# A change to a kernel

A Trainium2 kernel in raw Bass. Each change is traced through the code before it is run; then its result is given, and at the end why.

## The inputs

From the reference program:

~~~python
D_MODEL = 1024
BATCH = 1
SEQ = 256
DEPTH = 2
GRID_W = 64
CTX_LEN = 256
N_MIXERS = 4
Q_BLOCK = 128
ROPE_BASE = 10000.0
EPS = 1e-6
ADA_CHUNKS = 6
RET_HEADS = 4
RET_DK = D_MODEL // RET_HEADS
RET_DV = 2 * RET_DK
RET_CHUNK = 128
DIFF_HEADS = 8
DIFF_DH = D_MODEL // (2 * DIFF_HEADS)
DIFF_DV = 2 * DIFF_DH
NA_HEADS = 16
NA_DH = D_MODEL // NA_HEADS
NA_WIN_H = 8
NA_WIN_W = 16
MLA_HEADS = 16
MLA_Q_RANK = 256
MLA_KV_RANK = 128
MLA_NOPE = 64
MLA_ROPE = 32
MLA_V = 64
MLA_QK = MLA_NOPE + MLA_ROPE
FFN_HIDDEN = -(-8 * D_MODEL // (3 * 256)) * 256
N_MIXERS_2 = 2
D_FF = 4 * D_MODEL
CONV_WIDTH = 31
CONV_DIM = D_MODEL
MLSTM_INNER = 2 * D_MODEL
MLSTM_HEADS = 4
MLSTM_HEAD_DIM = MLSTM_INNER // MLSTM_HEADS
QKV_CONV_WIDTH = 5
CHUNK = 128
N_A = (DEPTH + 1) // 2
N_B = DEPTH // 2
ALPHA = (2 * DEPTH) ** 0.25
BETA = (8 * DEPTH) ** -0.25
LN_EPS = 1e-5
_drawn_inputs = setup_inputs
def setup_inputs(seed=0):
    out = dict(first_inputs(seed))
    for name, value in second_inputs(seed + 1).items():
        if name != "x":
            out[name + "_2"] = value
    return out
def setup_inputs(seed=0):
    import zlib
    import numpy as np
    out = dict(_drawn_inputs(seed))
    spreads = {}
    factors = {'ret_norm_g': 8.0,
     'diff_q_norm_g': 8.0,
     'diff_k_norm_g': 8.0,
     'diff_lambda': 8.0,
     'diff_subln_g': 24.052,
     'ada_b_2': 2.995,
     'conv_b_pw1_2': 8.0,
     'conv_b_dw_2': 8.0,
     'conv_ln_g_2': 35.719,
     'conv_ln_b_2': 41.824,
     'conv_b_pw2_2': 22.635,
     'ml_b_conv_2': 8.0,
     'ml_b_o_2': 26.115,
     'ml_gn_g_2': 28.546,
     'ml_skip_2': 28.586}
    for name, (base, spread) in spreads.items():
        noise = np.random.default_rng([zlib.crc32(name.encode()), seed]).standard_normal(out[name].shape)
        drawn = base * np.exp(spread * noise) if base else spread * noise
        out[name] = __import__('jax').numpy.asarray(drawn.astype(out[name].dtype))
    for name, factor in factors.items():
        out[name] = (out[name] * factor).astype(out[name].dtype)
    return out
~~~

## The kernel

This version passes the check below. Parts that the changes do not touch are left out, as marked.

~~~python
import math
from contextlib import ExitStack
import numpy as np
import concourse.bass as bass
from concourse import mybir
P = 128
D = 1024
LAT = 256
CTX = 256
TOK = LAT + CTX
DC = D // P
GRID_W = 64
RET_HEADS, RET_DK, RET_DV = 4, 256, 512
DIFF_HEADS, DIFF_DH, DIFF_DV = 8, 64, 128
# ... lines 15 to 17 left out
CONV_W, CONV_ROWS = 31, LAT // GRID_W
POOL_TAPS, TAP_RING = 11, 5
PE_TAPS = 5
DVE_TAPS = CONV_W - POOL_TAPS - PE_TAPS
# ... lines 22 to 34 left out
EPS, LN_EPS = 1e-6, 1e-5
ADA_TILES = 48
PHASES = [("ret_qk", 16), ("ret_v", 16), ("ret_g", 16), ("ret_out", 16), ("ffn0_in", 44), ("ffn0_out", 22),
# ... lines 38 to 42 left out
FIRST = {}
# ... lines 44 to 48 left out
COUNT = dict(PHASES)
# ... lines 50 to 60 left out
SLOTS = 4
LOOKAHEAD = SLOTS - 1
ADA_FIRST = 16
ADA_VECTOR = 11
VEC_LAYOUT = [("ret_norm_g", 16), ("diff_q_g", 1), ("diff_k_g", 1), ("subln_g", 1), ("ada_b", 4 * ADA_TILES),
# ... lines 66 to 72 stand in the diff
    VEC[_name] = _n
    _n += _count
N_VEC = _n
def program(nc, weights, ada, c_rows_d, x_t, ctx2_t, vecs_d, consts_d, ret_rope_d, ret_decay_d, diff_tab_d, lam_d,
# ... lines 77 to 82 left out
    MUL, ADD, SUB, MAX, MIN = ALU.mult, ALU.add, ALU.subtract, ALU.max, ALU.min
    ctx = ExitStack()
    with ctx:
# ... lines 86 to 88 left out
        K = 1024
# ... lines 90 to 92 left out
        X = at("x_res", [P, DC, TOK], 48 * K)
        H_AT, ARENA, TMP_AT, CONST_AT = 64 * K, 96 * K, 192 * K, 202 * K
        HHI = at("h_hi", [P, DC, TOK], H_AT, F32R)
        HLO = at("h_lo", [P, DC, TOK], H_AT + 16 * K, F32R)
        TMP = at("tmp", [P, 2560], TMP_AT)
        IDENT = at("ident", [P, P], CONST_AT)
# ... lines 99 to 105 stand in the diff
        def ada_area(name, offset):
            return (at(f"ada_junk_{name}", [P, 1024], offset), at(f"ada_ring_{name}", [P, 2, 1024], offset + 4 * K),
# ... lines 108 to 111 left out
        AREA_B, AREA_E, AREA_F = (ada_area("b", H_AT), ada_area("e", ARENA + 44 * K), ada_area("f", ARENA + 64 * K))
# ... lines 113 to 123 left out
        RSTAT = at("ret_stat", [P, 32], H_AT + 30 * K)
# ... lines 125 to 131 left out
        DQ = at("diff_q", [P, 8, LAT], ARENA)
        DK = at("diff_k", [P, 8, TOK], ARENA + 8 * K)
# ... lines 134 to 148 left out
        DCOL = at("diff_col", [P, 64], ARENA + 88 * K)
        CIN = at("conv_in", [P, 8, CONV_IN], ARENA)
        CTAP = at("conv_taps", [P, TAP_RING, CONV_OUT], ARENA + 20 * K)
        CACC = at("conv_acc", [P, 4, CONV_OUT], ARENA + 48 * K)
        CACCP = at("conv_acc_pool", [P, 2, CONV_OUT], ARENA + 58 * K)
        CZ = at("conv_z", [P, 8, TOK], ARENA + 32 * K)
# ... lines 155 to 193 left out
        PS = [ctx.enter_context(nc.psum_tensor(f"bank{i}", [P, 512], F32)) for i in range(8)]
        sems = {}
        def S(name):
            if name not in sems:
                sems[name] = ctx.enter_context(nc.semaphore(name))
            return sems[name]
        raw_full = [S(f"raw_full{s}") for s in range(SLOTS)]
        ada_full = [S(f"ada_full{s}") for s in range(2)]
        def vec(name, c=0, n=1):
            return VECS[:, VEC[name] + c:VEC[name] + c + n]
        def mod(layer, chunk, c, stream):
            a = layer * 2 * ADA_TILES + (chunk * DC + c) * 2 + stream
            return MOD[:, a:a + 1]
        STREAMS = ((0, slice(0, LAT)), (1, slice(LAT, TOK)))
        def streams(T):
            return STREAMS[:T // LAT]
        def tmp(i, n=512):
            return TMP[:, 512 * i:512 * i + n]
        def hbuf(c, n=512):
            return tmp((0, 1, 3, 4)[c % 4], n)
# ... lines 214 to 226 left out
        def bank_ready(eng, ph, o, group=0):
# ... lines 228 to 241 left out
        def _(sp):
# ... lines 243 to 253 left out
            def rows_and_ada(g, layer, area):
                first = 0 if layer < 2 else 2
# ... lines 256 to 259 left out
            def load_phase(ph, n_ada=0, g0=0, area=None, goes_on=False, at_tile=0):
# ... lines 261 to 265 left out
                def step(t, s, with_ada):
# ... lines 267 to 269 left out
                    if with_ada:
                        sp.wait_ge(S("ada_used"), t + (g0 + 1))
# ... lines 272 to 288 left out
            sp.dma_start(x_spill, X[:, :, :]).then_inc(S("stored"), 16)
            sp.wait_ge(S("stored"), 32)
            sp.wait_ge(S("raw_done"), 2 * DC)
# ... lines 292 to 297 left out
            sp.dma_start(X[:, :, :], x_spill).then_inc(S("x_back"), 16)
# ... lines 299 to 315 left out
            sp.dma_start(out_d, X[:, :, 0:LAT]).then_inc(S("stored"), 16)
            sp.wait_ge(S("stored"), 48)
        @block.gpsimd
        def _(pool):
            pool.dma_start(VECS[:, :], vecs_d).then_inc(S("vecs_in"), 16)
            pool.dma_start(X[:, :, :], x_t).then_inc(S("x_in"), 16)
# ... lines 322 to 348 stand in the diff
                pool.wait_ge(S("dqk_rot"), u + 1)
# ... lines 350 to 352 left out
            for h in range(DIFF_HEADS):
# ... lines 354 to 365 stand in the diff
                acc = CACCP[:, p % 2, :]
                for j in range(1, POOL_TAPS):
                    n = POOL_TAPS * p + j
                    pool.wait_ge(S("tap_done"), n + 1)
                    first = CTAP[:, (n - 1) % TAP_RING, :] if j == 1 else acc
                    own(pool.tensor_tensor(acc, first, CTAP[:, n % TAP_RING, :], ADD))
            def relu_lo(j, T):
                for n in range(2):
                    def tile(t, i, s, done=16 * (2 * j + n)):
                        pool.wait_ge(S("m_sq_done"), t + (done + 1))
                        pool.wait_ge(S("m_hi_done"), t + (done + 1))
# ... lines 377 to 385 stand in the diff
            pool.wait_ge(S("z_spilled"), 16)
# ... lines 387 to 393 left out
            pool.wait_ge(S("tile_done"), FIRST["ml_k"] + COUNT["ml_k"])
# ... lines 395 to 409 left out
            for c in range(MLC):
# ... lines 411 to 417 stand in the diff
            mm = nc.tensor.matmul
# ... lines 419 to 424 left out
            def gemm_rows(ph, T, m, free, body=8, granted=0, upd0=None, before=None, after=None):
                g0, kinds = FIRST[ph], len(free)
                for name in free:
                    pe.sem_inc(S(name), 8 // kinds)
                def tile(t, i, s):
                    slot, bank = (g0 + s) % SLOTS, s % 8
                    pe.wait_ge(S("w_lo_done"), t + (g0 + 1))
# ... lines 432 to 438 left out
                for s in range(LOOKAHEAD):
                    pe.wait_ge(S("w_lo_done"), g0 + s + 1)
                    pe.wait_ge(S(free[s % kinds]), granted + s // kinds + 1)
                if upd0 is not None:
                    pe.wait_ge(S("x_upd"), upd0 + LOOKAHEAD)
                for k in range(DC):
                    pe.wait_ge(S("h_lo_done"), m * DC + k + 1)
# ... lines 446 to 465 left out
            def gemm_cols(ph, T, hi, lo, ready, ready_base, bank_left=None):
                g0, n = FIRST[ph], COUNT[ph]
                for k in range(n):
                    slot = (g0 + k) % SLOTS
                    pe.wait_ge(S("w_lo_done"), g0 + k + 1)
                    pe.wait_ge(S(ready), ready_base + k + 1)
# ... lines 472 to 479 left out
            def gemm_tokens(ph, group, n_k, hi, lo, n_t, bank0, first_wait):
                g0 = FIRST[ph] + group * n_k
                for k in range(n_k):
                    slot = (g0 + k) % SLOTS
                    pe.wait_ge(S("w_lo_done"), g0 + k + 1)
                    for t in range(n_t):
                        tok = slice(t * P, (t + 1) * P)
                        for half in range(2):
                            if k == 0:
                                first_wait(2 * t + half)
# ... lines 490 to 494 left out
            def square_sums(q, T, bank):
                for c in range(DC):
                    pe.wait_ge(S("sq_done"), q * DC + c + 1)
                    mm(PS[bank][:, 0:T], ONES[:, :], tmp(3 + c % 2, T), start=c == 0, stop=c == DC - 1)\
                        .then_inc(S("sq_used"), 1)
            def feature_sums(z, T, ready, ready_base, bank):
                for c in range(DC):
                    pe.wait_ge(S(ready), ready_base + c + 1)
# ... lines 503 to 507 left out
            for n in range(ADA_VECTOR, ADA_FIRST):
                pe.wait_ge(S(f"ada_first{n // 4}"), 16 * 4)
                col = 2 * (n - ADA_VECTOR)
                for k in range(DC):
# ... lines 512 to 518 stand in the diff
                    if grp == 0:
                        pe.wait_ge(S("qk_free"), 8 + 8 + b + 1)
                    elif b == 0:
# ... lines 522 to 558 left out
            gemm_cols("ret_out", TOK, YHI, YLO, "ret_y_lo_done", 0)
# ... lines 560 to 566 stand in the diff
                fhi, flo = (FHI, FLO) if layer == 0 else (FHI1, FLO1)
                gemm_cols(f"ffn{layer}_out", T, fhi, flo, "f_lo_done", FFN_C * layer)
# ... lines 569 to 575 stand in the diff
                    for a in range(LOOKAHEAD):
                        pe.wait_ge(S("w_lo_done"), g0 + a + 1)
                    for k in range(DC):
                        pe.wait_ge(S("h_lo_done"), 2 * DC + k + 1)
# ... lines 580 to 584 left out
                elif LOOKAHEAD <= t < 16:
                    T = TOK if t < 8 else LAT
                    slot = (g0 + t) % SLOTS
                    pe.wait_ge(S("w_lo_done"), g0 + t + 1)
# ... lines 589 to 605 left out
                if 0 <= u < 16:
# ... lines 607 to 609 left out
                    src = DK[:, u, 0:LAT] if u < 8 else DQ[:, u - 8, :]
                    mm(PS[6 + u % 2][:, 0:LAT], D_ROT, src, start=True, stop=True).then_inc(S("dqk_rot"), 1)
# ... lines 612 to 662 left out
            def conv_taps(t):
# ... lines 664 to 668 left out
                for out0, rows, in0, pitch, n in ((0, CONV_ROWS, 0, ROW_PADDED, GRID_W), (LAT, 1, CONV_CTX, CTX, CTX)):
                    for j in range(PE_TAPS):
                        first = in0 + DVE_TAPS + j
                        last = mm(PS[2 * p % 8][:, out0:out0 + rows * n], CDIAG[:, p % 2, j, :],
                                  CIN[:, p, first:first + rows * pitch].rearrange("p (r w) -> p r w", w=pitch)[:, :, 0:n],
                                  start=j == 0, stop=j == PE_TAPS - 1)
                last.then_inc(S("conv_pe_done"), 1)
            gemm_rows("pw1", TOK, 4, ["pw1_gate_free", "pw1_a_free"], 16, before=conv_bank_left, after=conv_taps)
# ... lines 677 to 688 stand in the diff
                    gemm_cols(f"mlp{j}{half}_out", T, MHI, MLO, "mlp_free", before + 8,
# ... lines 690 to 696 stand in the diff
            gemm_rows("up_z", LAT, 6, ["z_free"])
# ... lines 698 to 727 left out
            def gemm_inner(ph, grp, x_base, kdone):
                g0 = FIRST[ph] + 16 * grp
                for k in range(MLC):
                    slot = (g0 + k) % SLOTS
                    pe.wait_ge(S("w_lo_done"), g0 + k + 1)
# ... lines 733 to 828 left out
        def _(act):
            def f(out, in_, func, **kw):
                return nc.scalar.activation(out, in_, func, **kw)
            own = Chain(act, S("act_own"))
            def hi(n, slot, first=False):
                act.wait_ge(raw_full[slot], raw_full_value(n, slot))
                if not first:
                    act.wait_ge(S("tile_done"), n - LOOKAHEAD)
                f(WHI[:, slot, :], RAW[:, slot, :], ACT.Copy).then_inc(S("w_hi_done"), 1)
            def hi_ahead(ph, t, s):
                n0 = FIRST[ph] + LOOKAHEAD
# ... lines 840 to 858 stand in the diff
                act.wait_ge(S("ls_u"), q + 1)
# ... lines 860 to 862 left out
            f(vec("c_cols", 0, 2 * DC), vec("c_cols", 0, 2 * DC), ACT.Silu).then_inc(S("silu_c_done"), 1)
            f(C_ROWS[:, 0:2, :], C_ROWS[:, 0:2, :], ACT.Silu).then_inc(S("silu_c_done"), 1)
            act.wait_ge(S("x_in"), 16)
            for c in range(DC):
# ... lines 867 to 877 stand in the diff
                hi_ahead("ret_qk", t, t)
# ... lines 879 to 893 left out
            for h in range(RET_HEADS):
# ... lines 895 to 899 left out
                for t in range(4):
                    n = 4 * h + t
                    st = 16 * (t % 2)
                    act.wait_ge(S("ret_var"), n + 1)
                    f(RSTAT[:, st + 9:st + 10], RSTAT[:, st + 8:st + 9], ACT.Sqrt).then_inc(S("ret_std"), 1)
# ... lines 905 to 907 left out
                    f(ON[:, t % 2, :], PS[3 + t][:, :], ACT.Identity, scale=RSTAT[:, st + 10:st + 11],
                      bias=RSTAT[:, st + 11:st + 12]).then_inc(S("on_done"), 1)
            act.wait_ge(S("ret_y_done"), 16)
            for c in range(16):
                f(YHI[:, c, :], RG[:, c, :], ACT.Copy).then_inc(S("ret_y_hi_done"), 1)
# ... lines 913 to 919 stand in the diff
                    hi_ahead(ph, t, s)
                    p = i * 4 + s // 2
                    if s % 2 == 0:
                        act.wait_ge(S("tile_done"), t + (FIRST[ph] + 1))
                        act.wait_ge(S(f"ffn{layer}_g_free"), p + 3)
                        f(tmp(3 + s // 2 % 2, T), PS[s][:, 0:T], ACT.Silu).then_inc(S(f"ffn{layer}_a_free"), 1)
                    else:
                        act.wait_ge(S(f"ffn{layer}_g_free"), p + 5)
                        f(fhi[:, p, 0:T], tmp(s // 2 % 2, T), ACT.Copy).then_inc(S("f_hi_done"), 1)
                tiles(act, COUNT[ph], 8, tile)
# ... lines 930 to 936 stand in the diff
                    hi_ahead("diff_qk", t, t)
# ... lines 938 to 943 left out
                    f(DRAWB[:, t % 4, 0:T], PS[t % 4][:, 0:T], ACT.Copy).then_inc(S("dqk_raw"), 1)
                u = t - 1
                if 0 <= u < 16:
                    T = TOK if u < 8 else LAT
                    act.wait_ge(S("dqk_var"), u + 1)
                    f(DRST[:, u % 2, 0:T], DRST[:, u % 2, 0:T], ACT.Sqrt).then_inc(S("dqk_std"), 1)
            for k in range(8):
                hi_ahead("diff_v", k, k)
            for b in range(1, 8, 2):
                bank_ready(act, "diff_v", b)
                f(DV[:, b // 2, 512:1024], PS[b][:, :], ACT.Copy).then_inc(S("v_free"), 1)
            act.wait_ge(S("lam_dot"), 1)
            f(DCOL[:, 2:4], DCOL[:, 2:4], ACT.Exp).then_inc(S("lam_exp"), 1)
            scale = DIFF_DH ** -0.5
            for u in range(16 + 2):
                if u < 16:
                    for m in range(2):
# ... lines 961 to 964 left out
                        f(DE[:, u % 2, m, :], PS[2 * (u % 2) + m][:, :], ACT.Exp, scale=scale,
                          bias=DCOL[:, col:col + 1], accum_out=DCOL[:, col + 4:col + 5]).then_inc(S("d_exp"), 1)
                a = u - 2
                if 0 <= a < 16:
# ... lines 969 to 971 left out
                    f(DPT[:, a % 2, :], PS[4 + a % 2][:, :], ACT.Copy).then_inc(S("d_pt"), 1)
            for h in range(DIFF_HEADS + 1):
# ... lines 974 to 979 left out
                if 0 <= g:
                    act.wait_ge(S("do_var"), g + 1)
                    f(tmp(1 + g % 2, LAT), tmp(1 + g % 2, LAT), ACT.Sqrt).then_inc(S("do_std"), 1)
            for h in range(DIFF_HEADS):
                act.wait_ge(S("do_norm"), h + 1)
# ... lines 985 to 991 stand in the diff
                f(CZ[:, p, 0:LAT].rearrange("p (r w) -> p r w", w=GRID_W),
                  acc[:, 0:CONV_CTX].rearrange("p (r w) -> p r w", w=ROW_PADDED)[:, :, 0:GRID_W],
                  ACT.Identity, bias=vec("b_dw", p))
                f(CZ[:, p, LAT:TOK], acc[:, CONV_CTX:CONV_CTX + CTX], ACT.Identity, bias=vec("b_dw", p))\
# ... lines 996 to 1003 left out
            for t in range(16):
                p, bank = t // 2, t % 8
# ... lines 1006 to 1011 left out
                else:
                    act.wait_ge(S("pw1_a_free"), 4 + p + 1)
                    for j in range(POOL_TAPS):
# ... lines 1015 to 1019 left out
                        f(CTAP[:, n % TAP_RING, :], CIN[:, p, tap:tap + CONV_OUT], ACT.Copy,
                          scale=vec("w_dw", p * CONV_W + tap)).then_inc(S("tap_done"), 1)
                    if p + 1 < DC:
                        conv_diag(p + 1)
# ... lines 1024 to 1030 stand in the diff
                    act.wait_ge(S("cz_lo_done"), c - 1)
                own(f(tmp(c % 2), CZ[:, c, :], ACT.Silu, scale=vec("conv_ln_g", c), bias=vec("conv_ln_b", c)))
# ... lines 1033 to 1040 stand in the diff
                        hi_ahead(ph, t, s)
                        act.wait_ge(S("tile_done"), t + (FIRST[ph] + 1))
                        act.wait_ge(S("mlp_free"), t + (before + 7))
                        f(tmp(3 + s % 2, T), PS[s][:, 0:T], ACT.Relu).then_inc(S("m_relu_done"), 1)
                        act.wait_ge(S("m_relu_done"), t + (done + 1))
# ... lines 1046 to 1054 stand in the diff
                f(XMHI[:, t, :], PS[s][:, :], ACT.Copy).then_inc(S("up_hi_done"), 1)
            tiles(act, 16, 8, up_x)
            def up_z(t, i, s):
                hi_ahead("up_z", t, s)
                act.wait_ge(S("tile_done"), t + (FIRST["up_z"] + 1))
# ... lines 1060 to 1068 left out
            for c in range(MLC):
# ... lines 1070 to 1072 left out
                f(tmp(c % 2), PS[1 + c % 2][:, :], ACT.Copy).then_inc(S("vt_done"), 1)
# ... lines 1074 to 1079 left out
            for g in range(4):
# ... lines 1081 to 1085 left out
                for n in range(4):
                    t, half = n // 2, n % 2
# ... lines 1088 to 1091 left out
            for k in range(-2, 32):
                if k >= 0:
                    hi_ahead("ml_q", k, k)
                if k + 2 < MLC:
                    f(XMHI[:, k + 2, :], XC[:, k + 2, :], ACT.Copy).then_inc(S("xc_hi_done"), 1)
# ... lines 1097 to 1135 left out
            f(GN_VAR, GN_VAR, ACT.Sqrt).then_inc(S("ret_std"), 1)
            act.wait_ge(S("ret_nmr"), 17)
            for h in range(ML_HEADS):
                z = MH[:, 0, 512 * h:512 * (h + 1)]
                f(z, z, ACT.Identity, scale=GN_RSTD[:, h:h + 1], bias=GN_NMR[:, h:h + 1]).then_inc(S("hn_done"), 1)
            for c in range(MLC):
                act.wait_ge(S("ml_y_raw"), c + 1)
                f(MYHI[:, c, :], tmp(c % 4, LAT), ACT.Copy).then_inc(S("ml_y_hi"), 1)
# ... lines 1144 to 1146 left out
        def _(dve):
            V = nc.vector
            own = Chain(dve, S("dve_own"))
            def lo(n, slot):
                dve.wait_ge(S("w_hi_done"), n + 1)
                V.tensor_tensor(WLO[:, slot, :], RAW[:, slot, :], WHI[:, slot, :].bitcast(F32), SUB)\
                    .then_inc(S("w_lo_done"), 1)
            def lo_ahead(ph, t, s):
                n0 = FIRST[ph] + LOOKAHEAD
                lo(t + n0, (n0 + s) % SLOTS)
# ... lines 1157 to 1162 left out
            def ada_tile(t, i, s, body, g0, area):
                dve.wait_ge(ada_full[s % 2], i * (8 * body) + 16 * ((g0 + s) // 2 + 1))
                if g0 or not isinstance(t, int) or t:
                    dve.wait_ge(S("ada_used"), t + g0)
                ada_product(t + (g0 + ADA_FIRST), area[1][:, s % 2, :], area).then_inc(S("ada_used"), 1)
# ... lines 1168 to 1176 left out
            def weights_only(ph, n_ada=0, g0=0, area=None):
                def both(t, i, s):
                    lo_ahead(ph, t, s)
# ... lines 1180 to 1201 stand in the diff
                for o in range(DC):
                    bank_ready(dve, ph, o)
                    for st, cols in streams(T):
                        last = V.scalar_tensor_tensor(X[:, o, cols], PS[o][:, cols], mod(layer, gate, o, st),
# ... lines 1206 to 1208 left out
            def layer_norm(ln, q, T, z):
                dve.wait_ge(S("ln_sum_done"), ln + 1)
                own(V.tensor_scalar(tmp(2, T), PS[0][:, 0:T], 1.0 / D, None, MUL))
# ... lines 1212 to 1218 stand in the diff
                V.tensor_scalar(u, e, 1.0, None, ADD).then_inc(S("ls_u"), 1)
                dve.wait_ge(S("ls_u"), q + 1)
                own(V.tensor_scalar(t1, u, -1.0, None, ADD))
                own(V.tensor_tensor(e, e, t1, SUB))
# ... lines 1223 to 1227 left out
                own(V.tensor_tensor(out, a, e, SUB))
            dve.wait_ge(S("silu_c_done"), 2)
            for n in range(ADA_VECTOR):
# ... lines 1231 to 1237 stand in the diff
            ada_finish(0, ADA_FIRST)
            dve.wait_ge(S("x_in"), 16)
            modulate(0, TOK, *mods(0, 0))
            dve.wait_ge(S("consts_in"), 48)
            for t in range(16):
                lo_ahead("ret_qk", t, t)
                rot = tmp(4)[:, t % 2 * LAT:(t % 2 + 1) * LAT]
                if t >= 2:
# ... lines 1246 to 1273 left out
            for h in range(RET_HEADS):
# ... lines 1275 to 1287 left out
                for t in range(4):
                    n, st = 4 * h + t, 16 * (t % 2)
# ... lines 1290 to 1298 left out
                    V.scalar_tensor_tensor(RSTAT[:, st + 11:st + 12], RSTAT[:, st + 6:st + 7], -1.0,
                                           RSTAT[:, st + 10:st + 11], MUL, MUL).then_inc(S("ret_nmr"), 1)
# ... lines 1301 to 1311 left out
            weights_only("ret_out", 16, 32, AREA_B)
            dve.wait_ge(S("ada_used"), 48)
# ... lines 1314 to 1320 stand in the diff
                def tile(t, i, s, t0=0):
                    lo_ahead(ph, t + t0, s + t0)
                    if layer == 0:
                        ada_tile(t, i, s, 8, 48 + t0, AREA_G)
                    if s % 2:
# ... lines 1326 to 1328 left out
                        dve.wait_ge(S(f"ffn{layer}_a_free"), p + 5)
                        V.tensor_tensor(raw, PS[s % 8][:, 0:T], tmp(3 + s // 2 % 2, T), MUL)\
                            .then_inc(S(f"ffn{layer}_g_free"), 1)
                        dve.wait_ge(S("f_hi_done"), p + (FFN_C * layer + 1))
                        V.tensor_tensor(flo[:, p, 0:T], raw, fhi[:, p, 0:T].bitcast(F32), SUB)\
                            .then_inc(S("f_lo_done"), 1)
                        dve.wait_ge(S("f_lo_done"), p + (FFN_C * layer + 1))
# ... lines 1336 to 1345 left out
                else:
                    tiles(dve, COUNT[ph], 8, tile)
                    rows_back(5)
                    weights_only("ffn1_out", 6, 114, AREA_E)
                    dve.wait_ge(S("ada_used"), 120)
# ... lines 1351 to 1357 stand in the diff
                    lo_ahead("diff_qk", t, t)
# ... lines 1359 to 1391 left out
            V.reduce_sum(DCOL[:, 3:4], DLAM[:, 128:192], AX.X).then_inc(S("lam_dot"), 1)
# ... lines 1393 to 1396 left out
            scale = DIFF_DH ** -0.5
# ... lines 1398 to 1487 left out
            for c in range(DC):
                V.tensor_tensor(CZ[:, c, :], CZ[:, c, :], tmp(2), MUL).then_inc(S("cz_norm"), 1)
            for c in range(DC):
                dve.wait_ge(S("cz_hi_done"), c + 1)
                V.tensor_tensor(HLO[:, c, :], tmp(c % 2), HHI[:, c, :].bitcast(F32), SUB).then_inc(S("cz_lo_done"), 1)
# ... lines 1493 to 1500 left out
            def norm_x(ln, q, T, g, b, j):
                layer_norm(ln, q, T, X)
                for c in range(DC):
                    last = V.tensor_tensor(X[:, c, 0:T], X[:, c, 0:T], tmp(2, T), MUL)
                own(last)
# ... lines 1506 to 1512 stand in the diff
                f_gain, f_bias = FUSE[:, 0:2 * DC], FUSE[:, 2 * DC:4 * DC]
                a_gain, a_bias = FUSE[:, 4 * DC:5 * DC], FUSE[:, 5 * DC:6 * DC]
                for st in range(2):
                    V.tensor_tensor(f_gain[:, st::2], sc[:, st::2], gain, MUL)
                    V.tensor_tensor(f_bias[:, st::2], sc[:, st::2], bias, MUL)
                V.tensor_scalar(a_gain, gain, ALPHA, None, MUL)
                own(V.tensor_scalar(a_bias, bias, ALPHA, None, MUL))
                own(V.tensor_tensor(f_bias, f_bias, sh, ADD))
# ... lines 1521 to 1536 stand in the diff
                        lo_ahead(ph, t, s)
                        if j == 0:
                            ada_tile(t, i, s, 8, 120 + 32 * n, AREA_F)
# ... lines 1540 to 1545 left out
                    tiles(dve, 16, 8, tile)
# ... lines 1547 to 1562 stand in the diff
            def up_x(t, i, s):
                lo_ahead("up_x", t, s)
# ... lines 1565 to 1571 stand in the diff
                for b in range(0, 8, 2):
# ... lines 1573 to 1791 left out
    return np.stack([a, b], axis=1).reshape(-1, P, 1024)
# ... lines 1793 to 1797 left out
def kernel(**inputs):
# ... lines 1799 to 1805 left out
    def mlp(j):
# ... lines 1807 to 1836 left out
    named = {
        "c_cols": np.stack([a["c"][0].reshape(DC, P).T, a["c_ctx"].reshape(DC, P).T], axis=2).reshape(P, 2 * DC),
        "ret_norm_g": _chunks(a["ret_norm_g"][0]),
        "diff_q_g": np.tile(a["diff_q_norm_g"][0], 2)[:, None],
        "diff_k_g": np.tile(a["diff_k_norm_g"][0], 2)[:, None],
# ... lines 1842 to 1852 left out
        "ln2_g": _chunks(a["ln2_g_2"].reshape(-1)), "ln2_b": _chunks(a["ln2_b_2"].reshape(-1)),
        "ml_b_conv": _chunks(a["ml_b_conv_2"][0]),
        "ml_w_conv": a["ml_w_conv_2"][0].T.reshape(MLC, P, ML_TAPS).transpose(1, 0, 2).reshape(P, -1),
        "gn_g": _chunks(a["ml_gn_g_2"][0]),
# ... lines 1857 to 1862 stand in the diff
    consts, ret_rope, ret_decay, diff_tab, sel = _constants()
    lam = np.broadcast_to(a["diff_lambda"][0].reshape(1, 256), (P, 256))
    b_o = np.broadcast_to(a["ml_b_o_2"][0].reshape(1, 4096), (P, 4096))
# ... lines 1866 to 1878 left out
~~~

## The check

Each version is built for the chip and then run in the instruction-level simulator with its race detector on. The run must end, and the outputs must be finite and agree with the reference within bounds. A version can fail by a data race, a semaphore race, a deadlock, NaN or inf, wrong values, a read of memory that it has not written, or a refusal by the build. The simulator fills memory that was never written with NaN and refuses most reads of bytes that still belong to an earlier tile. The race detector takes semaphore waits and drains, with what follows from them, as order. Queue order serves between TensorE's matmuls and transposes, except in the row-tile case below; on another engine it does not order a compute instruction's write after an earlier compute instruction's read, whatever the distance. It also counts as data races, when nothing orders them, two engines on one PSUM bank and 32-partition quadrant, reads included; two matmuls from different row tiles of one tiling mode into one bank and quadrant; and two Pool instructions in which different Q7 cores both read or both write the same 16 partitions, the cores being counted from each operand's start partition. A wait on an engine's compute instruction covers its earlier compute instructions. Most reads of SBUF or PSUM bytes last written under another tensor's name are refused, padding included.

## Change 1, to the kernel above

~~~diff
--- before.py
+++ after.py
@@ -66,7 +66,7 @@
               ("decay", 8), ("b_pw1", 16), ("w_dw", 8 * CONV_W), ("b_dw", 8), ("conv_ln_g", 8),
               ("conv_ln_b", 8), ("b_pw2", 8), ("ln1_g", 16), ("ln1_b", 16), ("ln2_g", 16), ("ln2_b", 16),
               ("ml_b_conv", 16), ("ml_w_conv", 16 * ML_TAPS), ("gn_g", 16), ("skip", 16), ("b_gate", 1), ("gate_sel", 2 * 36),
-              ("c_cols", 2 * DC)]
+              ("c_cols", 2 * DC), ("eps", 2)]
 VEC = {}
 _n = 0
 for _name, _count in VEC_LAYOUT:
@@ -99,7 +99,7 @@
         ONES = at("ones", [P, P], CONST_AT + 512)
         MOD = at("mod", [P, 4 * 2 * ADA_TILES], CONST_AT + 1024)
         VECS = at("vecs", [P, N_VEC], CONST_AT + 1024 + 1536)
-        FUSE_AT = CONST_AT + 1024 + 1536 + 4 * (N_VEC + N_VEC % 8)
+        FUSE_AT = CONST_AT + 1024 + 1536 + 4 * ((N_VEC + 7) // 8 * 8)
         FUSE = at("fuse", [P, 6 * DC], FUSE_AT)
         CELL = at("cell", [P, 2], FUSE_AT + 6 * DC * 4)
         assert base + FUSE_AT + 6 * DC * 4 + 8 <= nc.sbuf_usable_end
@@ -322,27 +322,19 @@
             pool.dma_start(IDENT[:, :], consts_d[0]).then_inc(S("consts_in"), 16)
             pool.dma_start(ONES[:, :], consts_d[1]).then_inc(S("consts_in"), 16)
             pool.dma_start(ROPE[:, :, :, :], ret_rope_d).then_inc(S("consts_in"), 16)
-            def lo_split(m, T):
-                for c in range(DC):
-                    pool.wait_ge(S("h_hi_done"), m * DC + c + 1)
-                    pool.tensor_tensor(HLO[:, c, 0:T], hbuf(c, T), HHI[:, c, 0:T].bitcast(F32), SUB)\
-                        .then_inc(S("h_lo_done"), 1)
             for n in range(LOOKAHEAD):
                 pool.wait_ge(S("w_hi_done"), n + 1)
                 pool.tensor_tensor(WLO[:, n, :], RAW[:, n, :], WHI[:, n, :].bitcast(F32), SUB)\
                     .then_inc(S("w_lo_done"), 1)
-            lo_split(0, TOK)
             for t in range(16):
                 pool.wait_ge(S("qk_free"), 8 + t + 1)
                 pool.tensor_tensor(QK[:, t, 0:LAT], QK[:, t, 0:LAT], tmp(4)[:, t % 2 * LAT:(t % 2 + 1) * LAT], ADD)\
                     .then_inc(S("qk_rope_done"), 1)
             pool.wait_ge(S("tile_done"), FIRST["ret_g"] + COUNT["ret_g"])
             pool.dma_start(DECAY_E[:, :, :], ret_decay_d).then_inc(S("decay_in"), 16)
-            lo_split(1, TOK)
             pool.wait_ge(S("tile_done"), FIRST["ffn0_out"] + COUNT["ffn0_out"])
             pool.dma_start(DTAB[:, :], diff_tab_d).then_inc(S("diff_tab_in"), 16)
             pool.dma_start(DLAM[:, :], lam_d).then_inc(S("diff_tab_in"), 16)
-            lo_split(2, TOK)
             own = Chain(pool, S("pool_own"))
             for u in range(16):
                 dst = DK[:, u, 0:LAT] if u < 8 else DQ[:, u - 8, :]
@@ -354,12 +346,10 @@
                 pool.wait_ge(S("do_hi_done"), h + 1)
                 pool.tensor_tensor(DOLO[:, h, :], DO[:, h, :], DOHI[:, h, :].bitcast(F32), SUB)\
                     .then_inc(S("do_lo_done"), 1)
-            lo_split(3, LAT)
             pool.wait_ge(S("h_lo_done"), 3 * DC)
             pool.dma_start(X[:, :, LAT:TOK], ctx2_t).then_inc(S("x_in"), 16)
             pool.wait_ge(S("tile_done"), FIRST["ffn1_out"] + COUNT["ffn1_out"])
             own(pool.memset(CIN[:, :, :], 0.0))
-            lo_split(4, TOK)
             for p in range(DC):
                 if p >= 2:
                     pool.wait_ge(S("conv_acc_done"), p - 1)
@@ -377,9 +367,8 @@
                         pool.tensor_tensor(MLO[:, t, 0:T], tmp(s % 2, T), MHI[:, t, 0:T].bitcast(F32), SUB)\
                             .then_inc(S("mlp_free"), 1)
                     tiles(pool, 16, 8, tile)
-            lo_split(5, TOK)
             relu_lo(0, TOK)
-            lo_split(6, TOK)
+            pool.wait_ge(S("h_lo_done"), 7 * DC)
             pool.dma_start(X[:, 0:3, LAT:TOK], w_gate_d).then_inc(S("ml_tables_in"), 16)
             pool.wait_ge(S("z_free"), 8 + MLC)
             pool.dma_start(z_spill, MZ[:, :, :]).then_inc(S("z_spilled"), 16)
@@ -411,7 +400,6 @@
                 pool.wait_ge(S("ml_y_hi"), c + 1)
                 pool.tensor_tensor(MYLO[:, c, :], tmp(c % 4, LAT), MYHI[:, c, :].bitcast(F32), SUB)\
                     .then_inc(S("ml_y_lo"), 1)
-            lo_split(7, LAT)
             relu_lo(1, LAT)
         @block.tensor
         def _(pe):
@@ -512,7 +500,7 @@
                     last = mm(PS[7][:, col:col + 2], ADA_RAW[:, n, k * P:(k + 1) * P], vec("c_cols", 2 * k, 2),
                               start=k == 0, stop=k == DC - 1)
             last.then_inc(S("ada_pe_done"), 1)
-            pe.wait_ge(S("var_done"), 1)
+            pe.wait_ge(S("std_done"), 1)
             gemm_rows("ret_qk", TOK, 0, ["qk_free"], 16)
             for grp in range(2):
                 def rv_free(b, grp=grp):
@@ -560,7 +548,7 @@
             def ffn(layer, T, q, m, xbase, in_free):
                 pe.wait_ge(S("x_upd"), xbase - DC + 1)
                 square_sums(q, T, 0)
-                pe.wait_ge(S("var_done"), q + 1)
+                pe.wait_ge(S("std_done"), q + 1)
                 gemm_rows(f"ffn{layer}_in", T, m, in_free)
                 for name in in_free:
                     pe.wait_ge(S(name), 4 + 22)
@@ -569,7 +557,7 @@
             ffn(0, TOK, 1, 1, 8, ["ffn0_a_free", "ffn0_g_free"])
             pe.wait_ge(S("x_upd"), 16 - DC + 1)
             square_sums(2, TOK, 0)
-            pe.wait_ge(S("var_done"), 3)
+            pe.wait_ge(S("std_done"), 3)
             g0 = FIRST["diff_qk"]
             for t in range(16 + 3):
                 if t == 0:
@@ -677,12 +665,12 @@
             pe.wait_ge(S("pw1_a_free"), 4 + 8)
             feature_sums(CZ, TOK, "conv_z_done", 0, 0)
             square_sums(4, TOK, 1)
-            pe.wait_ge(S("var_done"), 5)
+            pe.wait_ge(S("std_done"), 5)
             gemm_cols("pw2", TOK, HHI, HLO, "cz_lo_done", 0)
             def mlp(j, T, q, m, xbase):
                 feature_sums(X, T, "x_upd", xbase, 0)
                 square_sums(q, T, 1)
-                pe.wait_ge(S("var_done"), q + 1)
+                pe.wait_ge(S("std_done"), q + 1)
                 for n, half in enumerate("ab"):
                     before = 24 * (2 * j + n)
                     gemm_rows(f"mlp{j}{half}_in", T, m, ["mlp_free"], granted=before, upd0=xbase + 8 if n else None)
@@ -690,7 +678,7 @@
                               ("m_relu_done", 16 * (2 * j + n) + 8))
                 feature_sums(X, T, "x_upd", xbase + 16, 0)
                 square_sums(q + 1, T, 1)
-                pe.wait_ge(S("var_done"), q + 2)
+                pe.wait_ge(S("std_done"), q + 2)
             mlp(0, TOK, 5, 5, 32 + 0)
             gemm_rows("up_x", TOK, 6, ["up_free"])
             pe.wait_ge(S("up_free"), 8 + 16)
@@ -840,19 +828,27 @@
                 hi(t + n0, (n0 + s) % SLOTS, first=isinstance(t, int) and t + n0 < SLOTS)
             def weights_only(ph):
                 tiles(act, COUNT[ph], SLOTS, lambda t, i, s: hi_ahead(ph, t, s))
-            def squares(q, T, z, ready, ready_base):
+            def std(q, T, bank, ln=0):
+                act.wait_ge(S("sq_used"), DC * (q + 1))
+                f(tmp(2, T), PS[bank][:, 0:T], ACT.Sqrt, scale=1.0 / D, bias=vec("eps", ln)).then_inc(S("std_done"), 1)
+            def squares(q, T, z, ready, ready_base, bank=0):
                 for c in range(DC):
                     act.wait_ge(S(ready), ready_base + c + 1)
                     if c >= 2:
                         act.wait_ge(S("sq_used"), q * DC + c - 1)
                     f(tmp(3 + c % 2, T), z[:, c, 0:T], ACT.Square).then_inc(S("sq_done"), 1)
                 f(CELL[:, 1:2], ONES[:, 0:1], ACT.Sqrt)
-                act.wait_ge(S("var_done"), q + 1)
-                f(tmp(2, T), tmp(2, T), ACT.Sqrt).then_inc(S("std_done"), 1)
-            def h_hi(m, T):
+                std(q, T, bank, bank)
+            def h_hi(m, T, shift):
                 for c in range(DC):
                     act.wait_ge(S("raw_done"), m * DC + c + 1)
-                    f(HHI[:, c, 0:T], hbuf(c, T), ACT.Copy).then_inc(S("h_hi_done"), 1)
+                    for st, cols in STREAMS[:T // LAT]:
+                        last = f(HHI[:, c, cols], hbuf(c)[:, cols], ACT.Identity, bias=shift(c, st))
+                    last.then_inc(S("h_hi_done"), 1)
+            def shifts(layer, first):
+                return lambda c, st: mod(layer, first, c, st)
+            def fused_shift(c, st):
+                return FUSE[:, 2 * DC + 2 * c + st:2 * DC + 2 * c + st + 1]
             def log_sigmoid(q, a, e, u, l):
                 act.wait_ge(S("ls_abs"), q + 1)
                 f(e, a, ACT.Exp, scale=-1.0).then_inc(S("ls_exp"), 1)
@@ -867,11 +863,10 @@
                 if c >= 2:
                     act.wait_ge(S("sq_used"), c - 1)
                 f(tmp(3 + c % 2), X[:, c, :], ACT.Square).then_inc(S("sq_done"), 1)
-            act.wait_ge(S("var_done"), 1)
-            f(tmp(2), tmp(2), ACT.Sqrt).then_inc(S("std_done"), 1)
+            std(0, TOK, 0)
             for n in range(LOOKAHEAD):
                 hi(n, n, first=True)
-            h_hi(0, TOK)
+            h_hi(0, TOK, shifts(0, 0))
             act.wait_ge(S("c_rows2_in"), 16)
             f(C_ROWS[:, 2:4, :], C_ROWS[:, 2:4, :], ACT.Silu).then_inc(S("silu_c_done"), 1)
             for t in range(16):
@@ -913,7 +908,7 @@
             weights_only("ret_out")
             def ffn(layer, T, q, m, x0):
                 squares(q, T, X, "x_upd", x0)
-                h_hi(m, T)
+                h_hi(m, T, shifts(layer, 3))
                 ph = f"ffn{layer}_in"
                 fhi = FHI if layer == 0 else FHI1
                 def tile(t, i, s):
@@ -930,7 +925,7 @@
                 weights_only(f"ffn{layer}_out")
             ffn(0, TOK, 1, 1, 0)
             squares(2, TOK, X, "x_upd", 8)
-            h_hi(2, TOK)
+            h_hi(2, TOK, shifts(1, 0))
             for t in range(16 + 3):
                 if t < 16:
                     T = TOK if t < 8 else LAT
@@ -985,7 +980,7 @@
                 f(DOHI[:, h, :], DO[:, h, :], ACT.Copy).then_inc(S("do_hi_done"), 1)
             weights_only("diff_out")
             ffn(1, LAT, 3, 3, 16)
-            h_hi(4, TOK)
+            h_hi(4, TOK, shifts(2, 0))
             def conv_z(p):
                 acc = CACC[:, 2 * (p % 2), :]
                 act.wait_ge(S("conv_acc_done"), p + 1)
@@ -1024,7 +1019,7 @@
                     if p:
                         conv_z(p - 1)
             conv_z(DC - 1)
-            squares(4, TOK, CZ, "z_centered", 0)
+            squares(4, TOK, CZ, "z_centered", 0, 1)
             for c in range(DC):
                 act.wait_ge(S("cz_norm"), c + 1)
                 if c >= 2:
@@ -1033,8 +1028,8 @@
                 f(HHI[:, c, :], tmp(c % 2), ACT.Copy).then_inc(S("cz_hi_done"), 1)
             weights_only("pw2")
             def mlp(j, T, q, m, ln):
-                squares(q, T, X, "z_centered", ln * DC)
-                h_hi(m, T)
+                squares(q, T, X, "z_centered", ln * DC, 1)
+                h_hi(m, T, fused_shift)
                 for n, half in enumerate("ab"):
                     ph, before, done = f"mlp{j}{half}_in", 24 * (2 * j + n), 16 * (2 * j + n)
                     def tile(t, i, s):
@@ -1046,9 +1041,9 @@
                         f(MHI[:, t, 0:T], tmp(3 + s % 2, T), ACT.Square).then_inc(S("m_hi_done"), 1)
                     tiles(act, 16, 8, tile)
                     weights_only(f"mlp{j}{half}_out")
-                squares(q + 1, T, X, "z_centered", (ln + 1) * DC)
+                squares(q + 1, T, X, "z_centered", (ln + 1) * DC, 1)
             mlp(0, TOK, 5, 5, 1)
-            h_hi(6, TOK)
+            h_hi(6, TOK, fused_shift)
             def up_x(t, i, s):
                 hi_ahead("up_x", t, s)
                 act.wait_ge(S("tile_done"), t + (FIRST["up_x"] + 1))
@@ -1180,22 +1175,28 @@
                     ada_tile(t, i, s, SLOTS, g0, area)
                 tiles(dve, n_ada, SLOTS, both)
                 tiles(dve, COUNT[ph] - n_ada, SLOTS, lambda t, i, s: lo_ahead(ph, t + n_ada, s + n_ada))
-            def variance(q, T, bank, eps):
-                dve.wait_ge(S("sq_used"), DC * (q + 1))
-                V.tensor_scalar(tmp(2, T), PS[bank][:, 0:T], 1.0 / D, eps, MUL, ADD).then_inc(S("var_done"), 1)
+            def inverse_std(q, T):
                 dve.wait_ge(S("std_done"), q + 1)
                 own(V.reciprocal(tmp(2, T), tmp(2, T)))
             def modulate(m, T, scale, shift, normed=True):
-                for c in range(DC):
-                    if c >= 4:
-                        dve.wait_ge(S("h_lo_done"), m * DC + c - 3)
-                    src = X[:, c, :]
-                    if normed:
-                        src = hbuf(c)
-                        own(V.tensor_tensor(hbuf(c, T), X[:, c, 0:T], tmp(2, T), MUL))
-                    for st, cols in streams(T):
-                        last = V.tensor_scalar(hbuf(c)[:, cols], src[:, cols], scale(c, st), shift(c, st), MUL, ADD)
-                    last.then_inc(S("raw_done"), 1)
+                for c in range(DC + 1):
+                    if c < DC:
+                        if c >= 4:
+                            dve.wait_ge(S("h_lo_done"), m * DC + c - 3)
+                        for st, cols in streams(T):
+                            if normed:
+                                last = V.scalar_tensor_tensor(hbuf(c)[:, cols], X[:, c, cols], scale(c, st),
+                                                              tmp(2)[:, cols], MUL, MUL)
+                            else:
+                                last = V.tensor_scalar(hbuf(c)[:, cols], X[:, c, cols], scale(c, st), None, MUL)
+                        last.then_inc(S("raw_done"), 1)
+                    g = c - 1
+                    if g >= 0:
+                        dve.wait_ge(S("h_hi_done"), m * DC + g + 1)
+                        for st, cols in streams(T):
+                            last = V.scalar_tensor_tensor(HLO[:, g, cols], hbuf(g)[:, cols], shift(g, st),
+                                                          HHI[:, g, cols].bitcast(F32), ADD, SUB)
+                        last.then_inc(S("h_lo_done"), 1)
             def mods(layer, first):
                 return (lambda c, st: mod(layer, first + 1, c, st)), (lambda c, st: mod(layer, first, c, st))
             def residual(ph, T, layer, gate, x0):
@@ -1212,7 +1213,7 @@
                 for c in range(DC):
                     V.tensor_tensor(z[:, c, 0:T], z[:, c, 0:T], tmp(2, T), SUB).then_inc(S("z_centered"), 1)
                 dve.wait_ge(S("z_centered"), DC * (ln + 1))
-                variance(q, T, 1, LN_EPS)
+                inverse_std(q, T)
             def log_sigmoid(q, x, a, e, u, l, t1, out):
                 V.scalar_tensor_tensor(a, x, -1.0, x, MUL, MAX).then_inc(S("ls_abs"), 1)
                 dve.wait_ge(S("ls_exp"), q + 1)
@@ -1231,7 +1232,7 @@
                 dve.wait_ge(S(f"ada_first{n // 4}"), 16 * 4)
                 own(ada_product(n, ADA_RAW[:, n, :], AREA_A))
                 if n == 7:
-                    variance(0, TOK, 0, EPS)
+                    inverse_std(0, TOK)
             dve.wait_ge(S("ada_pe_done"), 1)
             own(V.tensor_copy(MOD[:, 2 * ADA_VECTOR:2 * ADA_FIRST], PS[7][:, 0:2 * (ADA_FIRST - ADA_VECTOR)]))
             dve.wait_ge(S("vecs_in"), 16)
@@ -1314,7 +1315,7 @@
             ada_finish(48, 64)
             residual("ret_out", TOK, 0, 2, 0)
             def ffn(layer, T, q, m, x0):
-                variance(q, T, 0, EPS)
+                inverse_std(q, T)
                 modulate(m, T, *mods(layer, 3))
                 ph = f"ffn{layer}_in"
                 fhi, flo = (FHI, FLO) if layer == 0 else (FHI1, FLO1)
@@ -1351,7 +1352,7 @@
                     ada_finish(128, 136)
                 residual(f"ffn{layer}_out", T, layer, 5, x0)
             ffn(0, TOK, 1, 1, 8)
-            variance(2, TOK, 0, EPS)
+            inverse_std(2, TOK)
             modulate(2, TOK, *mods(1, 0))
             for t in range(16 + 3):
                 if t < 16:
@@ -1506,7 +1507,7 @@
                 for c in range(DC):
                     V.tensor_scalar(X[:, c, 0:T], X[:, c, 0:T], vec(g, 8 * j + c), vec(b, 8 * j + c), MUL, ADD)\
                         .then_inc(S("x_final"), 1)
-            def norm_modulate(ln, q, m, T, g, b, j, layer, first, keep):
+            def norm_modulate(ln, q, m, T, g, b, j, layer, first):
                 a = layer * 2 * ADA_TILES
                 sc, sh = (MOD[:, a + 2 * DC * k:a + 2 * DC * (k + 1)] for k in (first + 1, first))
                 gain, bias = vec(g, 8 * j, DC), vec(b, 8 * j, DC)
@@ -1521,16 +1522,20 @@
                 layer_norm(ln, q, T, X)
                 modulate(m, T, lambda c, st: f_gain[:, 2 * c + st:2 * c + st + 1],
                          lambda c, st: f_bias[:, 2 * c + st:2 * c + st + 1])
-                for c in range(DC):
-                    last = V.tensor_tensor(X[:, c, 0:keep], X[:, c, 0:keep], tmp(2, keep), MUL)
-                own(last)
-                for c in range(DC):
-                    last = V.tensor_scalar(X[:, c, 0:keep], X[:, c, 0:keep], a_gain[:, c:c + 1], a_bias[:, c:c + 1],
-                                           MUL, ADD)
-                own(last)
+            def keep_x(c, T):
+                own(V.tensor_tensor(X[:, c, 0:T], X[:, c, 0:T], tmp(2, T), MUL))
+                a_gain, a_bias = FUSE[:, 4 * DC:5 * DC], FUSE[:, 5 * DC:6 * DC]
+                own(V.tensor_scalar(X[:, c, 0:T], X[:, c, 0:T], a_gain[:, c:c + 1], a_bias[:, c:c + 1], MUL, ADD))
+            def weights_and_keep(ph, T, n_ada=0, g0=0, area=None):
+                for t in range(COUNT[ph]):
+                    lo_ahead(ph, t, t)
+                    if t < n_ada:
+                        ada_tile(t, 0, t, SLOTS, g0, area)
+                    if 4 <= t < 4 + DC:
+                        keep_x(t - 4, T)
             def mlp(j, T, q, m, ln, x0):
                 layer = 2 + j
-                norm_modulate(ln, q, m, T, "ln1_g", "ln1_b", j, layer, 3, T)
+                norm_modulate(ln, q, m, T, "ln1_g", "ln1_b", j, layer, 3)
                 for n, half in enumerate("ab"):
                     ph, before, done = f"mlp{j}{half}_in", 24 * (2 * j + n), 16 * (2 * j + n)
                     def tile(t, i, s):
@@ -1547,16 +1552,18 @@
                     if j == 0 and n == 0:
                         dve.wait_ge(S("ada_used"), 136)
                         ada_finish(136, 144)
-                        weights_only("mlp0a_out", 16, 136, AREA_F)
+                        weights_and_keep("mlp0a_out", T, 16, 136, AREA_F)
                     elif j == 0:
                         weights_only("mlp0b_out", 8, 168, AREA_F)
                         dve.wait_ge(S("ada_used"), 176)
                         ada_finish(144, 192)
+                    elif n == 0:
+                        weights_and_keep("mlp1a_out", T)
                     else:
-                        weights_only(f"mlp{j}{half}_out")
+                        weights_only("mlp1b_out")
                     residual(f"mlp{j}{half}_out", T, layer, 5, x0 + 8 * n)
                 if j == 0:
-                    norm_modulate(ln + 1, q + 1, 6, T, "ln2_g", "ln2_b", j, 3, 0, LAT)
+                    norm_modulate(ln + 1, q + 1, 6, T, "ln2_g", "ln2_b", j, 3, 0)
                 else:
                     norm_x(ln + 1, q + 1, T, "ln2_g", "ln2_b", j)
             mlp(0, TOK, 5, 5, 1, 40)
@@ -1565,7 +1572,7 @@
                 dve.wait_ge(S("up_hi_done"), t + 1)
                 V.tensor_tensor(XMLO[:, t, :], PS[s][:, :], XMHI[:, t, :].bitcast(F32), SUB).then_inc(S("up_free"), 1)
             tiles(dve, 16, 8, up_x)
-            weights_only("up_z")
+            weights_and_keep("up_z", LAT)
             for grp in range(2):
                 for k in range(16):
                     lo_ahead("ml_v", 16 * grp + k, 16 * grp + k)
@@ -1857,6 +1864,7 @@
         "skip": _chunks(a["ml_skip_2"][0]),
         "b_gate": b_gate,
         "gate_sel": gate_sel,
+        "eps": np.broadcast_to(np.array([[EPS, LN_EPS]], f32), (P, 2)),
     }
     vecs = np.concatenate([named[name] for name, _ in VEC_LAYOUT], axis=1)
     assert vecs.shape == (P, N_VEC)
~~~

### Trace

Step 1. The hunks, in order.
- `VEC_LAYOUT` gains `("eps", 2)` and `FUSE_AT` rounds `N_VEC` up to a multiple of 8.
- Pool loses `lo_split` for m = 0 to 7 and gains `pool.wait_ge(S("h_lo_done"), 7 * DC)` before the `w_gate_d` DMA.
- PE: every printed `var_done` wait becomes a `std_done` wait.
- ACT: `std` reads PS[0] or PS[1] with Sqrt, scale 1/D and bias `eps`, into tmp(2). `h_hi` adds the shift while writing HHI.
- DVE: `variance` becomes `inverse_std`. `modulate` writes hbuf, then HLO, and increments `h_lo_done`.
- DVE: the scaling of X moves from `norm_modulate` to `keep_x`, inside `weights_and_keep` for mlp0a_out, mlp1a_out and up_z.
- Host: the `eps` columns are filled.

Step 2. Layout and `eps`. Columns come from `VEC_LAYOUT` on both sides, and `np.broadcast_to(..., (P, 2))` gives two. `squares` passes bank 0 or 1 also as the eps index: 0 is EPS, 1 is LN_EPS. The LN callers pass 1 and the RMS callers default to 0. ACT reads VECS in the `c_cols` Silu before `std(0, TOK, 0)`, so that earlier read already needs the VECS DMA; its wait is among lines left out. Growth is 8 to about 60 bytes; the total cannot be formed.

Step 3. Does ACT overwrite tmp(2) while DVE still reads it? `squares` waits for `x_upd` or `z_centered`, both incremented by DVE after its earlier uses of tmp(2), and a wait covers earlier instructions. In `layer_norm` the subtraction that reads tmp(2) itself increments `z_centered`. For the banks, `std` waits for `sq_used` at 8(q+1), and PE holds its next gemm for `std_done` at q+1. For LN, ACT is past `z_centered`, hence past DVE's read of PS[0]. These orders hold.

Step 4. `modulate(0)` by hand. At c = 0, hbuf(0) = tmp(0) is written and `raw_done` goes to 1. At c = 1, tmp(1) is written; DVE then waits for `h_hi_done` at 1 and writes HLO chunk 0, so `h_lo_done` is 1. At c = 4 tmp(0) is reused after `h_lo_done` at 1, which covers DVE's own read, and ACT's read is covered by `h_hi_done` at 1. At c = 8 only chunk 7 remains, and `h_lo_done` is 8. The value is (x·scale·rstd + shift) − hi, with the same shift on both engines; `fused_shift` indexes 2·DC + 2c + st, the f_bias layout. There is no cycle: ACT needs `raw_done` c+1, which DVE gives before it waits.
Whether the scale columns of MOD are complete at c = 0 depends on how `ada_finish` ends, which is left out; nothing rests on it.

Step 5. `keep_x`. X remains centred until `weights_and_keep`; t = 4 to 11 treat chunks 0 to 7. The residual follows in DVE order. The last lo waits for `h_hi_done`, which follows every `raw_done`, so the reads of X precede its writes. tmp(2) must survive; the printed mlp tiles use tmp(s % 2) and tmp(3 + s % 2). With i = 0 and s = t, `ada_tile` waits for 16·((136+t)//2+1), equal to the loop's value. The gate DMA into X columns LAT:TOK waits for 56, after `modulate(6)`'s last read. That new wait closes the question.

Step 6. What order went away with Pool's `lo_split(0, TOK)`? Pool still has
`for n in range(LOOKAHEAD): pool.wait_ge(S("w_hi_done"), n + 1)` ... `.then_inc(S("w_lo_done"), 1)`, that is, tiles 0, 1 and 2. DVE's `lo` increments the same `w_lo_done`, starting with `lo_ahead("ret_qk", 0, 0)`: n = 3, slot 3.
Before the change, Pool's HLO work came after those three increments in its queue, and `modulate(0)` waited for Pool's `h_lo_done` at c = 4. A wait on an engine's compute instruction covers its earlier compute instructions, so DVE could reach `lo(3)` only after Pool's three increments.
Now `h_lo_done` is DVE's own. Its foreign wait in `modulate(0)` is `h_hi_done`, from ACT.

Step 7. Does another wait restore that order? DVE's `lo(3)` waits for `w_hi_done` at 4. ACT's `hi(3)` is called with `first=True`, since t + n0 = 3 < 4, so it skips the `tile_done` wait and needs only the raw DMA. `x_in`, `vecs_in` and `consts_in` come from DMAs that Pool issues before its three splits, so they say nothing of the splits. `ada_pe_done` is PE's, signalled before `gemm_rows("ret_qk")`. `std_done` is ACT's.
So Pool may be at n = 0 while DVE finishes `lo(3)`. PE's prologue `pe.wait_ge(S("w_lo_done"), g0 + s + 1)` asks for 1, 2 and 3. The value 1 can come from Pool's tile 0 or from DVE's tile 3; with the second, PE reads WLO slot 0 unwritten. The Trainium skill's architecture page has the engines run in parallel and synchronise only through semaphores; Pool probably being earlier in time is no order. The counts 1 to 3 can be met by different increments: a semaphore race.
From `lo(4)` on, `hi(4)` waits for `tile_done` at 1, behind PE; only tile 3 is loose.

Step 8. The other order that Pool's splits carried. `own(pool.memset(CIN[:, :, :], 0.0))` preceded `lo_split(4, TOK)`, whose `h_lo_done` PE awaited for pw1; that put the memset before the writing of CIN from pw1's tiles. Now those increments are DVE's. The printed lines show no foreign wait on `pool_own`. The writers of CIN and their waits are left out, so a data race there is probable, not shown.
The ctx2 DMA may now be issued before `modulate(3)`. Its `h_lo_done` at 24 covers `modulate(2)`, the last printed use of those columns before m = 4; it holds on the printed lines.

Step 9. Weighing. The earliest fault is `w_lo_done` at the start of ret_qk: two engines increment it with no order, and PE waits for values that either can give. It is in the dependency structure on every schedule. The CIN race would come far later. A read of an unwritten WLO slot needs an unlikely delay of Pool, so a race report is the more likely first failure. The forecast is a semaphore race.

Verdict before the run: it fails with a semaphore race (chance of passing: 7 in 100).

### Result

The version failed with a semaphore race.

~~~text
SemaphoreRace: DVE (I-21913) increments semaphore 112:w_lo_done from 3 to 4 and is not ordered after SP (I-166)'s wait for it >= 1, which can be met by Pool (I-2037) (incremented it to 1) and also by this update: on hardware the wait may pass after either.
~~~

## Trying a fix

Steps 6 and 7 found this: DVE's I-21913 is `lo(3)`, taking `w_lo_done` from 3 to 4 with no order after Pool's I-2037. SP's wait >= 1 meets the race that the trace put at PE. Step 8's lost CIN order, likely a second fault, is mended too.

~~~diff
--- before.py
+++ after.py
@@ -350,5 +350,6 @@
             pool.dma_start(X[:, :, LAT:TOK], ctx2_t).then_inc(S("x_in"), 16)
             pool.wait_ge(S("tile_done"), FIRST["ffn1_out"] + COUNT["ffn1_out"])
-            own(pool.memset(CIN[:, :, :], 0.0))
+            pool.memset(CIN[:, :, :], 0.0).then_inc(S("cin_zeroed"), 1)
+            pool.wait_ge(S("cin_zeroed"), 1)
             for p in range(DC):
                 if p >= 2:
@@ -662,4 +663,5 @@
                                   start=j == 0, stop=j == PE_TAPS - 1)
                 last.then_inc(S("conv_pe_done"), 1)
+            pe.wait_ge(S("cin_zeroed"), 1)
             gemm_rows("pw1", TOK, 4, ["pw1_gate_free", "pw1_a_free"], 16, before=conv_bank_left, after=conv_taps)
             pe.wait_ge(S("pw1_a_free"), 4 + 8)
@@ -1240,4 +1242,5 @@
             dve.wait_ge(S("x_in"), 16)
             modulate(0, TOK, *mods(0, 0))
+            dve.wait_ge(S("w_lo_done"), LOOKAHEAD)
             dve.wait_ge(S("consts_in"), 48)
             for t in range(16):
~~~

DVE increments `w_lo_done` only after all three of Pool's increments, so counts 1 to 3 are Pool's alone. Pool needs only `w_hi_done` 1 to 3, given before `h_hi(0)`, so no cycle arises. PE holds pw1 until CIN is cleared, as the old split did; Pool needs only phases already finished. The new semaphore must fit the 256 on the core, of which some are reserved, and left-out users of tmp(2) or `pool_own` remain a risk. Passing is the likelier result. Chance of passing: 80 in 100.

The patched version deadlocked.

~~~text
DeadlockException: Deadlock detected!
simulate(): machine quiescent with 53 timeline(s) still parked — deadlock:
  core 0 I-19227: parked on SemWait { wait: SyncWait { sync_type: semaphore, id: 196, ant_name: Some("pw1_a_free"), wait_mode: sem_ge_imm, wait_value: Some(5), wait_reg: None }, receive_overhead_ns: 8 }
  core 0 I-19228: parked on DeviceAcquire { device: Engine { engine: Activation, component: WAIT_STAGE }, role: OTHER, parts: DeviceParts { mask: 65535, mode: 0 } }
  core 0 I-19229: parked on DeviceAcquire { device: Engine { engine: Activation, component: WAIT_STAGE }, role: OTHER, parts: DeviceParts { mask: 65535, mode: 0 } }
  core 0 I-19230: parked on DeviceAcquire { device: Engine { engine: Activation, component: WAIT_STAGE }, role: OTHER, parts: DeviceParts { mask: 65535, mode: 0 } }
[cut]
~~~

### A second try, on top of the first

The first fault is gone: the run is past ret_qk and in pw1, so the `w_lo_done` wait held. The deadlock most likely comes from the first patch's second part. I-19227 is ACT's `act.wait_ge(S("pw1_a_free"), 4 + p + 1)` at p = 0. PE's `sem_inc` gives 4, and the fifth must come from the consumer of pw1's second tile. The message is cut before that consumer. The patch replaced `own(pool.memset(...))`, which took one increment from `pool_own`; Pool's next printed one needs `tap_done`, which ACT gives only after this wait. A left-out wait on `pool_own`, likely before the first write of CIN, would then never be met. Such a wait would also order CIN without `cin_zeroed`. A repair can give the increment back; with it the added PE wait can go.

~~~diff
--- before.py
+++ after.py
@@ -350,6 +350,5 @@
             pool.dma_start(X[:, :, LAT:TOK], ctx2_t).then_inc(S("x_in"), 16)
             pool.wait_ge(S("tile_done"), FIRST["ffn1_out"] + COUNT["ffn1_out"])
-            pool.memset(CIN[:, :, :], 0.0).then_inc(S("cin_zeroed"), 1)
-            pool.wait_ge(S("cin_zeroed"), 1)
+            own(pool.memset(CIN[:, :, :], 0.0))
             for p in range(DC):
                 if p >= 2:
@@ -663,5 +662,4 @@
                                   start=j == 0, stop=j == PE_TAPS - 1)
                 last.then_inc(S("conv_pe_done"), 1)
-            pe.wait_ge(S("cin_zeroed"), 1)
             gemm_rows("pw1", TOK, 4, ["pw1_gate_free", "pw1_a_free"], 16, before=conv_bank_left, after=conv_taps)
             pe.wait_ge(S("pw1_a_free"), 4 + 8)
~~~

The count of `pool_own` is again what the original kernel had, so a left-out wait on it is met by the memset, and CIN's writer starts after the clearing. `w_lo_done` keeps its repair. If no such wait exists, the deadlock has another cause and returns, or the CIN race appears. Later phases, with `keep_x` and the fused shifts, have not yet run under the detector, which leaves some risk. Chance of passing: 80 in 100.

The patched version passed the check.

The run confirms the `w_lo_done` wait; the patched version was not run on a chip. The patch cures the fault and keeps the whole change. It gives up only the freedom of DVE to start tile 3 before Pool's splits are done. The first try's "likely a second fault" guessed at left-out lines: the detector reports no race with the original CIN lines back. The wait on `pool_own` is a guess too; the pass fits it without showing it.

## Why change 1 failed

A count that two engines can reach with no order between them names no tile: an increment that a wait does not count, and that could meet it in a counted one's place, must come after the wait or after the counted increments. The message applies that rule. Before the change, DVE's wait at c = 4 for Pool's `h_lo_done` gave the second order, since Pool's HLO work followed its three increments.

A chip can be harmed too: the Trainium skill's page "Trainium Architecture — The Big Picture" has engines synchronise only through semaphores, and PE's prologue value 3 could be Pool's tiles 0 and 1 plus DVE's tile 3, with WLO slot 2 unwritten. That schedule was not run.

The deadlock of the first try was of its own making. A wait for a count is met only if the increments given still add up to that count, and that try took one from `pool_own`; the wait that missed it likely stands in left-out lines.

The trace in hindsight. Steps 6 and 7 decided it.

Step 7, "PE reads WLO slot 0 unwritten", is false: the prologue waits up to 3 first, so with tile 3 alone early Pool has done tiles 0 and 1, and slot 2 is the one missing. Step 2, "8 to about 60 bytes", is false: by the remainder of `N_VEC`, `FUSE_AT` moves by −16 to +32 bytes.

Step 8 rested on left-out CIN lines. The patched version keeps the change's CIN lines and passes, so the "probable" data race is not reported there; likely left-out waits order it.

To carry over. When work moves off an engine that also gives the first increments of a shared semaphore, check whether another engine's waits on the removed instructions were what kept that engine's increments of that semaphore behind the first ones.
